# A change to a kernel

A Trainium2 kernel in raw Bass. Each change is traced through the code before it is run; then its result is given, and at the end why.

## The inputs

From the reference program:

~~~python
D_MODEL = 1024
BATCH = 1
SEQ = 512
DEPTH = 2
GRID_W = 64
Q_BLOCK = 128
NORM_EPS = 1e-6
ROPE_THETA = 10000.0
HY_D = 256
HY_ORDER = 2
HY_EMB = 33
HY_BANDS = (HY_EMB - 1) // 2
HY_FILTER_HIDDEN = 64
HY_DECAY_TARGET = 1e-2
HY_FAST_DECAY_PCT = 0.3
HY_SLOW_DECAY_PCT = 1.5
GQA_HEADS = 8
GQA_KV_HEADS = 2
GQA_HEAD_DIM = 64
MLA_HEADS = 4
MLA_Q_RANK = 256
MLA_KV_RANK = 128
MLA_NOPE_DIM = 64
MLA_ROPE_DIM = 32
MLA_V_DIM = 64
D_MIX = HY_D + GQA_HEADS * GQA_HEAD_DIM + MLA_HEADS * MLA_V_DIM
D_FF = 2816
IN_SPLITS = ((HY_ORDER + 1) * HY_D, GQA_HEADS * GQA_HEAD_DIM, GQA_KV_HEADS * GQA_HEAD_DIM,
             GQA_KV_HEADS * GQA_HEAD_DIM, MLA_Q_RANK, MLA_KV_RANK, MLA_ROPE_DIM)
D_IN = 1952
kernel_name = 'hybrid_hyena_gqa_mla_encoder'
F32 = jnp.float32
~~~

The reference program's inputs, by name, type and shape:

~~~text
x: float32 [1, 512, 1024]
mix_pre_norm: float32 [2, 1024]
w_in: float32 [2, 1024, 1952]
hy_conv_w: float32 [2, 3, 768]
hy_conv_b: float32 [2, 768]
hy_filt_w1: float32 [2, 33, 64]
hy_filt_b1: float32 [2, 64]
hy_filt_freq1: float32 [2, 64]
hy_filt_w2: float32 [2, 64, 64]
hy_filt_b2: float32 [2, 64]
hy_filt_freq2: float32 [2, 64]
hy_filt_w3: float32 [2, 64, 1024]
hy_skip: float32 [2, 2, 256]
gqa_q_norm: float32 [2, 64]
gqa_k_norm: float32 [2, 64]
mla_q_a_norm: float32 [2, 256]
mla_w_uq: float32 [2, 256, 384]
mla_kv_a_norm: float32 [2, 128]
mla_w_ukv: float32 [2, 128, 512]
hy_out_norm: float32 [2, 256]
gqa_out_norm: float32 [2, 512]
mla_out_norm: float32 [2, 256]
w_out: float32 [2, 1024, 1024]
mix_post_norm: float32 [2, 1024]
ffn_pre_norm: float32 [2, 1024]
w_up: float32 [2, 1024, 5632]
ffn_conv_w: float32 [2, 3, 5632]
ffn_conv_b: float32 [2, 5632]
w_down: float32 [2, 2816, 1024]
ffn_post_norm: float32 [2, 1024]
~~~

## The kernel

This version passes the check below. Parts that the changes do not touch are left out, as marked.

~~~python
from contextlib import ExitStack
import concourse.bass as bass
import numpy as np
from concourse import mybir
F32 = mybir.dt.float32
F32R = mybir.dt.float32r
ACT = mybir.ActivationFunctionType
ALU = mybir.AluOpType
AX = mybir.AxisListType
P = 128
DM, T, DEPTH = 1024, 512, 2
DC = DM // P
TC = T // P
GRID_W = 64
EPS = 1e-6
HD, HEMB, HHID = 256, 33, 64
GH, GKV, GD = 8, 2, 64
MH, MQR, MKVR, MN, MR, MV = 4, 256, 128, 64, 32, 64
MD = MN + MR
DFF = 2816
FC = DFF // P
D_IN = 3 * HD + GH * GD + 2 * GKV * GD + MQR + MKVR + MR
# ... lines 23 to 25 left out
C_K = C_Q + GH * GD // P
# ... lines 27 to 32 left out
I_OUT = WIN
I_UP = I_OUT + DC
I_DOWN = I_UP + 2 * FC
DOWN_PARTS = [(0, FC % ITEM)] + [(k, ITEM) for k in range(FC % ITEM, FC, ITEM)]
ITEMS = I_DOWN + DC * len(DOWN_PARTS)
assert DEPTH == 2 and DEPTH * HHID == P
assert I_OUT % 2 == 0 and I_UP % 2 == 0 and I_DOWN % 2 == 0 and ITEMS % 2 == 0
FOURTH = [I_UP + 2, ITEMS + I_UP + 2]
def third(lay, n):
    lay, n = lay + n // ITEMS, n % ITEMS
    return n in (2, I_OUT + DC - 1, I_UP + 3, ITEMS - 1 if lay < DEPTH - 1 else LAST)
def freed(lay, n):
    lay, n = lay + n // ITEMS, n % ITEMS
    g = lay * ITEMS + n
    if n in (4, I_OUT + DC - 1, I_UP + 1, I_UP + 3, I_UP + 4, I_UP + 5, ITEMS - 1) or (lay > 0 and n == 1):
        return g - 1
    if lay == DEPTH - 1 and n == LAST:
        return g - 1
    if n == 2:
        return g
    return g + 1
def split(lay, n):
# ... lines 55 to 61 stand in the diff
    return 2 * (c + 1) if q == 0 else (2 * q + half) * DC + c + 1
PM = {}
_at = 0
for _name, _n in (("mix_pre", DC), ("hy_w", 18), ("hy_b", 6), ("skip", 4), ("mqa", 2), ("mkva", 1),
                  ("g_out", DC), ("mix_post", DC), ("ffn_pre", DC), ("ffn_post", DC), ("gq", 1), ("gk", 1)):
    PM[_name] = _at
    _at += _n
PM_A = _at
PM["ffn_w0"], PM["ffn_w1"], PM["ffn_w2"], PM["ffn_b"] = P, P + 2 * FC, 2 * P, 2 * P + 2 * FC
PM_ROWS = [PM_A, 4 * FC, 4 * FC]
# ... lines 72 to 83 left out
def build(nc, a, out):
    ctx = ExitStack()
    with ctx:
# ... lines 87 to 111 left out
        nm = sb("nm", [P, 2, TC])
        st = sb("st", [P, TC, 5])
        with ExitStack() as s:
            gh = sb("gh", [P, DC, T], F32R, s)
            gl = sb("gl", [P, DC, T], F32R, s)
        tsum = sb("tsum", [P, 2, 2, T])
        probT3 = sb("probT3", [P, TC, T])
        probT0 = sb("probT0", [P, TC, T])
        mqf = sb("mqf", [P, MH, T])
        with ExitStack() as s:
            tb = sb("tb", [P, DC, T], F32, s)
            xout = sb("xout", [P, TC, DM], F32, s)
        with ExitStack() as s:
            fh = sb("fh", [P, FC, T], F32R, s)
            fl = sb("fl", [P, FC, T], F32R, s)
            gact = sb("gact", [P, T], F32, s)
            fprod = sb("fprod", [P, T], F32, s)
        with ExitStack() as s:
            xio = sb("xio", [P, TC, DM], F32, s)
# ... lines 131 to 139 left out
        qf = sb("qf", [P, GH // 2, T])
# ... lines 141 to 145 left out
        vg = sb("vg", [P, TC, GKV * GD])
# ... lines 147 to 170 left out
        with ExitStack() as s:
            with ExitStack() as s2:
# ... lines 173 to 177 left out
                uqr = sb("uqr", [P, 2, MH * MD], F32, s2)
                uqh = sb("uqh", [P, 2, MH * MD], F32R, s2)
                uql = sb("uql", [P, 2, MH * MD], F32R, s2)
# ... lines 181 to 185 left out
            mkf = sb("mkf", [P, MH, T], F32, s)
            mv = sb("mv", [P, TC, MH * MV], F32, s)
            probT1 = sb("probT1", [P, TC, T], F32, s)
            qpe = sb("qpe", [P, T], F32, s)
            krs = sb("krs", [P, T], F32, s)
            diag = sb("diag", [P, 2, T], F32R, s)
            q2c = sb("q2c", [P, T], F32R, s)
# ... lines 193 to 199 stand in the diff
        ps = ctx.enter_context(nc.psum_tensor("ps", [P, 8, T], F32))
        S = {}
        for name in (
                "ident_in", "fconst_in", "fw2_in", "const_in", "x_in0", "x_in1", "x_in2", "x_in3", "pre_in", "par_in", "w3_in",
                "filt_in", "tab_in", "mla_in", "raw0", "raw1", "z_in", "sw_in0", "sw_in1", "kr_in", "mk_in", "mq_in", "out_sem",
                "raw_ok", "const_ok", "x_tr", "x_first", "fst_tr", "pre_tr", "pre_ok", "par_tr", "par_ok", "f_mm", "f_arg", "f_sin",
                "hi_ready", "lo_ready", "z_hi", "z_lo", "pe_item",
                "x_new", "gh_ready", "gl_ready", "xsq", "xsq_used", "xstat", "rbc_ready",
                "y_half", "ysq", "ysq_used", "ycopy", "stat_post", "rms_post", "t_ready",
# ... lines 209 to 211 left out
                "q2hi", "q2lo", "m_hi", "n_tile", "nmax", "shift", "s_tile", "p_ready", "summed", "pv", "den_mm", "den_inv",
                "y_pair", "q_roped",
                "mhi", "mlo", "b7_full", "b7_free",
                "gsq", "gsq_used", "gstat", "gstd", "y_norm", "ygh", "ygl",
                "f_evac", "f_conv1", "f_conv", "f_gelu", "f_prod", "f_hi", "f_lo",
                "xt_tr", "xt_copy", "g_in", "y_done", "y_sq", "y_gain", "r_inv", "o_done", "dve_self", "act_self"):
            S[name] = sem(name)
        dve_self = S["dve_self"]
# ... lines 220 to 230 stand in the diff
        GROUPS = [(uc, 0, 2, 0), (qf, 0, 4, 2), (cq, 0, 2, 6)]
        B7 = [("n", 0), ("n", 1), ("pe", 0), ("k", 0), ("k", 1)] + [("v", i) for i in range(TC)]
        B7_FIRST = {1: 0, 2: 2, 4: 3, 7: 6, 8: 7}
        B7_SECOND = {1: 1, 4: 4, 6: 5, 8: 8}
        B7_ORDER = [("item", 0), ("item", 1), ("item", 2), ("den", 0), ("item", 3), ("item", 4), ("den", 1), ("group", 0),
                    ("item", 5), ("item", 6), ("den", 2), ("item", 7), ("item", 8), ("den", 3), ("group", 1), ("den", 4),
                    ("den", 5), ("group", 2)]
        HEADS = GH + MH
        PAIRS = HEADS // 2
        N_TILES = HEADS * TC
        S_BANK = lambda h, sc: 2 + (h * TC + sc) % 3
        N_BANK = lambda h, qc: (h * TC + qc) % 2
        assert N_TILES % 3 == 0 and N_TILES % 2 == 0
        SCALE = MD ** -0.5
        @block.sync
        def _(sp):
# ... lines 247 to 252 left out
            def item(lay, n, src, tiles=ITEM, cols=P):
# ... lines 254 to 256 left out
                dst = raw[:, slot, :].rearrange("p (c n) -> p c n", n=P)[:, 0:tiles, 0:cols]
# ... lines 258 to 268 left out
            def x_quarter(i):
                cols = slice(i * DM // 4, (i + 1) * DM // 4)
                sp.dma_start(xio[:, :, cols], tok[:, :, cols]).then_inc(S[f"x_in{i}"], 16)
# ... lines 272 to 277 left out
            for i, n in enumerate(("hy_filt_b1", "hy_filt_freq1", "hy_filt_b2", "hy_filt_freq2")):
# ... lines 279 to 284 left out
            for l in range(DEPTH):
                at = slice(l * HHID, (l + 1) * HHID)
                sp.dma_start(fw2[at, at], a["hy_filt_w2"][l]).then_inc(S["fw2_in"], 16)
            item(0, 1, w_in[0:1, :, :, P:2 * P])
            g0 = PM["g_out"]
            rows = [(PM["hy_w"], 0, a["hy_conv_w"].rearrange("l k n -> l (k n)")),
# ... lines 291 to 295 left out
                    (0, 1, a["ffn_conv_w"][:, 0, :]), (2 * FC, 1, a["ffn_conv_w"][:, 1, :]),
                    (0, 2, a["ffn_conv_w"][:, 2, :]), (2 * FC, 2, a["ffn_conv_b"])]
# ... lines 298 to 315 left out
            for lay in range(DEPTH):
                if lay:
                    item(lay, 2, w_in[lay:lay + 1, :, :, 2 * P:3 * P])
                    sp.wait_ge(S["rms_post"], 4 * lay)
# ... lines 320 to 335 left out
                for c in range(2):
                    sp.dma_start(uqr[:, c, 0:MH * MN].rearrange("p (h n) -> p h n", h=MH), uq[c, :, :, 0:MN]
                                 ).then_inc(S["mla_in"], 16)
                    for half in range(2):
                        at, n0 = MH * (MN + half * MR // 2), MN + half * MR // 2
# ... lines 341 to 358 left out
                for hh in range(MH):
                    sp.dma_start(mkf[MN:MD, hh, :], kr[MN:MD, :]).then_inc(S["mk_in"], 16)
# ... lines 361 to 363 left out
                sp.wait_ge(S["mk_in"], (lay + 1) * 16 * MH)
# ... lines 365 to 373 left out
                if lay == DEPTH - 1:
                    for kk in range(FC):
                        item(lay, I_DOWN + kk, a["w_down"][lay:lay + 1, kk * P:(kk + 1) * P, :].rearrange("o p (c n) -> o p c n", n=P))
                    sp.wait_ge(S["f_prod"], DEPTH * FC)
# ... lines 378 to 389 left out
            for tt in range(TC):
                for dh in range(2):
                    sp.wait_ge(S["o_done"], 2 * tt + dh + 1)
                    sp.dma_start(res[:, tt, dh * T:(dh + 1) * T], xres[2 * tt + dh]).then_inc(S["out_sem"], 16)
            sp.wait_ge(S["out_sem"], 16 * DC)
        @block.gpsimd
        def _(pool):
# ... lines 397 to 407 left out
            def add(lay, b):
                for half in range(2):
                    for c in range(DC):
# ... lines 411 to 414 left out
                        nc.gpsimd.tensor_tensor(x, x, tb[:, c, HALF[half]], ALU.add).then_inc(S["x_new"], 1)
# ... lines 416 to 419 left out
            for lay in range(DEPTH):
# ... lines 421 to 423 left out
                def q_lo(h):
                    half = h % 2
                    rows, other = slice(half * GD, (half + 1) * GD), slice((1 - half) * GD, (2 - half) * GD)
                    pool.wait_ge(S["q2hi"], lay * GH + h + 1)
                    nc.gpsimd.tensor_tensor(Q2[h % 3][other, :], qf[rows, h // 2, :], Q2[h % 3][rows, :].bitcast(F32),
                                            ALU.subtract).then_inc(S["q2lo"], 1)
                def shift(h):
                    pool.wait_ge(S["nmax"], lay * N_TILES + (h + 1) * TC)
                    if h >= 2:
                        pool.wait_ge(S["s_tile"], lay * N_TILES + (h - 1) * TC)
                    nc.gpsimd.tensor_tensor(diag[:, h % 2, :].rearrange("p (c n) -> p c n", c=TC),
                                            ident[:].unsqueeze(1).to_broadcast([P, TC, P]),
                                            nm[:, h % 2, :].unsqueeze(2).to_broadcast([P, TC, P]),
# ... lines 437 to 439 left out
                pool.wait_ge(S["q2lo"], lay * GH + 1)
                q_lo(1)
                pool.wait_ge(S["q2lo"], lay * GH + 2)
                lo(lay * ITEMS + I_OUT, 0)
                shift(0)
                pool.wait_ge(S["shift"], lay * HEADS + 1)
                q_lo(2)
                pool.wait_ge(S["q2lo"], lay * GH + 3)
                for h in range(1, HEADS):
                    shift(h)
                    if 2 <= h < GH - 1:
                        pool.wait_ge(S["shift"], lay * HEADS + h + 1)
                        q_lo(h + 1)
                        pool.wait_ge(S["q2lo"], lay * GH + h + 2)
                    if h == GH - 1:
                        lo(lay * ITEMS + I_OUT + 1, 1)
                for n in range(I_OUT + 2, I_UP + 1, 2):
# ... lines 457 to 462 left out
                for n in range(I_UP + 2, ITEMS + 1 if lay < DEPTH - 1 else LAST, 2):
                    for slot in range(2):
                        if n + slot != I_UP + 2:
# ... lines 466 to 469 left out
        def _(act):
            A = nc.scalar.activation
            def hi(lay, n, slot):
                g = lay * ITEMS + n
                act.wait_ge(S[f"raw{slot}"], 16 * (g // 2 + 1 - (0 if slot else sum(z < g for z in FOURTH))))
                act.wait_ge(S["pe_item"], freed(lay, n))
                A(xh[:] if third(lay, n) else wh[:, slot, :], raw[:, slot, :], ACT.Copy).then_inc(S["hi_ready"], 1)
# ... lines 477 to 486 left out
            def prep(q, off, half, cs):
                cols = HALF[half]
                for c in cs:
                    act.wait_ge(S["x_new"], chunk(q, half, c))
                    A(gh[:, c, cols], xT[:, c, cols], ACT.Copy, scale=pm[:, bass.ds(off + c, 1)]
                      ).then_inc(S["gh_ready"], 1)
            def prep_squares(q, lay, n):
                for c in range(DC):
                    if c == 4:
                        hi(lay, n + 1, (n + 1) % 2)
                    if c >= 2:
                        act.wait_ge(S["xsq_used"], q * DC + c - 1)
                    A(ps[:, SQ_BANKS[q % 2][c % 2], :], xT[:, c, :], ACT.Square).then_inc(S["xsq"], 1)
            def prep_root(q):
                act.wait_ge(S["xstat"], q + 1)
                inverse_root(rbc[:], std[:], ps[:, SQ_BANKS[q % 2][0], :], DM).then_inc(S["rbc_ready"], 1)
            def ysquare(lay, b, m):
# ... lines 504 to 511 stand in the diff
                    act.wait_ge(S["ysq_used"], (lay * 2 + b) * (DC - 1) + m - 1)
                    act.wait_ge(S["y_half"], lay * 2 + b + 1)
                else:
                    act.wait_ge(S["pe_item"], lay * ITEMS + (I_UP if b == 0 else ITEMS) + 2)
                A(sq[:, m % 2, HALF[half]], ps[:, LAST_BANK[b][half], HALF[half]], ACT.Square).then_inc(S["ysq"], 1)
            def post(lay, b, half):
                act.wait_ge(S["stat_post"], (lay * 2 + b) * 2 + half + 1)
                inverse_root(rr[:, 0, HALF[half]], std[:, HALF[half]], ps[:, STAT_BANK[b], HALF[half]], DM
                             ).then_inc(S["rms_post"], 1)
            def new_stream(lay, b, n):
# ... lines 522 to 528 left out
                hi(lay, n, n % 2)
                prep(q, off, 1, range(DC))
                prep_squares(q, lay, n)
                if b == 0:
                    hi(lay, n + 2, n % 2)
# ... lines 534 to 537 left out
            def x_copy(c):
                act.wait_ge(S["x_tr"], c + 1)
                A(xT[:, c, :], ps[:, c % 4, :], ACT.Copy).then_inc(S["x_first"], 1)
            def x_scale(c):
                A(gh[:, c, :], ps[:, c % 4, :], ACT.Copy, scale=pm[:, PM["mix_pre"] + c:PM["mix_pre"] + c + 1]
# ... lines 543 to 545 left out
            A(pm[:, PM["mix_pre"]:PM["mix_pre"] + DC], ps[:, 4, 0:DC], ACT.Copy).then_inc(S["pre_ok"], 1)
# ... lines 547 to 550 left out
            for c in range(2, DC):
                x_copy(c)
                x_scale(c)
                if c == 4:
                    hi(0, 0, 0)
                if c == 6:
                    hi(0, 1, 1)
            sines(0)
            for c in range(DC):
# ... lines 560 to 563 left out
                A(ps[:, SQ_BANKS[0][c % 2], :], xT[:, c, :], ACT.Square).then_inc(S["xsq"], 1)
                if c == 3:
                    hi(0, 2, 0)
            for i in range(3 * DEPTH):
                act.wait_ge(S["par_tr"], 3 * (i // 3 + 1))
                first, n = DC if i == 0 else 0, PM_ROWS[i % 3]
                A(pm[:, i * P + first:i * P + n], ps[:, 4 + i // 3, i % 3 * P + first:i % 3 * P + n], ACT.Copy
                  ).then_inc(S["par_ok"], 1)
            hi(0, 3, 1)
# ... lines 573 to 577 left out
            for lay in range(DEPTH):
# ... lines 579 to 598 left out
                def khi():
                    act.wait_ge(S["roped"], lay * 6 + 5)
                    for kv in range(GKV):
                        rows = slice(kv * GD, (kv + 1) * GD)
                        for half in range(2):
                            A(ka[half * GD:(half + 1) * GD, kv, :], cv[rows, 0, :], ACT.Copy, scale=GD ** -0.5).then_inc(S["khi"], 1)
                def q_hi(h):
                    rows = slice((h % 2) * GD, (h % 2 + 1) * GD)
                    if h >= 3:
                        act.wait_ge(S["s_tile"], lay * N_TILES + TC * (h - 2))
                    A(Q2[h % 3][rows, :], qf[rows, h // 2, :], ACT.Copy).then_inc(S["q2hi"], 1)
                def filt_copy(k):
# ... lines 611 to 613 left out
                    A(yt[:, 0, :], ps[:, 4 + 2 * (k % 2), :], ACT.Copy).then_inc(S["fd_copy"], 1)
                def u_copy(o):
                    act.wait_ge(S["ha_mm"], lay * 2 + o + 1)
                    A(ut[:].rearrange("p (b c) d -> p b (c d)", b=2), ps[:, 4:6, :], ACT.Copy).then_inc(S["hu_copy"], 1)
                def e_copy(o):
                    act.wait_ge(S["he_mm"], lay * 2 + o + 1)
                    A(ebuf[:], ps[:, 6:8, :], ACT.Copy).then_inc(S["he_copy"], 1)
                for t in range(WIN):
                    if t >= 3:
                        hi(lay, t + 1, (t + 1) % 2)
# ... lines 624 to 649 left out
                    if t == C_K + 4:
# ... lines 651 to 655 left out
                        for dst, src in ((uqh, uqr), (ukh, ukr)):
                            A(dst[:], src[:], ACT.Copy).then_inc(S["mhi"], 1)
                act.wait_ge(S["h_done"], lay * 2 + 2)
                act.wait_ge(S["nrm"], lay * 7 + 6)
                A(cqh[:], cq[:], ACT.Copy).then_inc(S["mhi"], 1)
# ... lines 661 to 666 left out
                def group_root(g):
                    act.wait_ge(S["gstat"], lay * 3 + g + 1)
                    if g == 2:
                        act.wait_ge(S["y_norm"], lay * DC + GROUPS[1][3])
                    inverse_root(groot[g], cv[:, 0, :], ps[:, 7, :], GROUPS[g][2] * P).then_inc(S["gstd"], 1)
                    act.wait_ge(S["gstd"], lay * 3 + g + 1)
                def group_hi(g):
                    src, _, n, c0 = GROUPS[g]
                    for c in range(n):
                        act.wait_ge(S["y_norm"], lay * DC + c0 + c + 1)
                        A(yh[:, c0 + c, :], src[:, c, :], ACT.Copy).then_inc(S["ygh"], 1)
                def bank7(k):
                    kind, i = B7[k]
                    dst, scale = (mqf, 1.0) if kind == "n" else (mkf, SCALE)
# ... lines 681 to 694 stand in the diff
                    if h >= 4 and sc == 0:
                        act.wait_ge(S["pv"], lay * PAIRS + (h - 4) // 2 + 1)
                        act.wait_ge(S["summed"], lay * HEADS + h - 3)
                    A(probT[h % 4][:, sc, :], ps[:, S_BANK(h, sc), :], ACT.Exp).then_inc(S["p_ready"], 1)
                def inverse(p):
                    act.wait_ge(S["den_mm"], lay * PAIRS + p + 1)
# ... lines 701 to 703 left out
                    act.wait_ge(S["den_inv"], lay * PAIRS + p + 1)
                act.wait_ge(S["pe_item"], lay * ITEMS + I_OUT + 2)
                for h in range(HEADS):
                    exp(h, 0)
                    if h == 0:
# ... lines 709 to 737 stand in the diff
                        group_square(3)
                        group_square(4)
                    if h == 9:
                        act.wait_ge(S["b7_full"], lay * len(B7) + len(B7))
                        group_hi(0)
                    if h == 10:
# ... lines 744 to 752 left out
                group_root(2)
                act.wait_ge(S["s_tile"], (lay + 1) * N_TILES)
                group_hi(2)
                for m in range(DC - 1):
                    act.wait_ge(S["pe_item"], lay * ITEMS + I_OUT + m + 3)
                    hi(lay, I_OUT + m + 2, m % 2)
                    ysquare(lay, 0, m)
                    if m == 2:
                        act.wait_ge(S["z_in"], 16 * (lay + 1))
                        A(zh[:], zraw[:], ACT.Copy).then_inc(S["z_hi"], 1)
                hi(lay, I_UP + 1, 1)
                new_stream(lay, 0, I_UP + 3)
                tables("gelu_apprx_tanh_and_others")
                for j in range(FC):
                    r = lay * FC + j
                    def tap(k):
                        act.wait_ge(S["f_evac"], r * 2 + k + 1)
                        A(cv[:, k, :], pad[:, k, 1:T + 1], ACT.Identity,
# ... lines 771 to 782 stand in the diff
                        act.wait_ge(S["xt_tr"], g + 1)
                        A(xres[g], ps[:, g % 2, :], ACT.Copy).then_inc(S["xt_copy"], 1)
                    act.wait_ge(S["f_prod"], r + 1)
                    A(fh[:, j:j + 1, :], fprod[:].rearrange("p (o t) -> p o t", o=1), ACT.Copy).then_inc(S["f_hi"], 1)
                tables("natural_log_exp_and_others")
                if lay == DEPTH - 1:
                    for n in range(I_DOWN + 3, LAST + 1):
                        hi(lay, n, n % 2)
                    continue
                for m in range(DC):
                    for i in range(len(DOWN_PARTS)):
                        n = I_DOWN + 3 * m + i
                        if (m or i) and (m < DC - 1 or i < 2):
                            hi(lay, n + 2, n % 2)
                    if m < DC - 1:
                        act.wait_ge(S["pe_item"], lay * ITEMS + I_DOWN + 3 * m + 2 + 3)
                        ysquare(lay, 1, m)
                hi(lay, ITEMS + 1, 1)
                new_stream(lay, 1, ITEMS + 2)
                C.join()
            for tt in range(TC):
                s0, s1, part, log, r = (st[:, tt, i:i + 1] for i in range(5))
# ... lines 805 to 808 left out
                C.do(A(part, s0, ACT.Identity, bias=eps[:, 0:1], scale=1.0 / DM))
# ... lines 810 to 813 left out
                C.do(A(log, s1, ACT.Ln, bias=part, scale=1.0 / DM))
# ... lines 815 to 817 left out
        def _(pe):
# ... lines 819 to 822 left out
            pe.sem_inc(S["pe_item"], 2)
            pe.wait_ge(S["ident_in"], 16)
            for c in range(DC):
# ... lines 826 to 830 left out
                for t in range(TC):
# ... lines 832 to 845 left out
                                        ).then_inc(S["par_tr"], 1)
            def x_stat(q):
                pe.wait_ge(S["xsq_used"], q * DC + DC)
                mm(ps[:, SQ_BANKS[q % 2][0], :], ones, acc[:], start=True, stop=True).then_inc(S["xstat"], 1)
            def stat_post(lay, b, half):
# ... lines 851 to 857 stand in the diff
                pe.wait_ge(S["ysq"], (lay * 2 + b) * (DC + 1) + DC + half)
                mm(ps[:, bank, cols], ones, sq[:, (DC - 1) % 2, cols], start=False, stop=True).then_inc(S["stat_post"], 1)
            def weights(lay, n):
                if lay * ITEMS + n in FOURTH:
                    return zh[:], zl[:]
                return (xh[:], xl[:]) if third(lay, n) else (wh[:, n % 2, :], wl[:, n % 2, :])
            def triple(lay, n, k, bank, cols, rh, rl, kx, start, stop):
                h, l = weights(lay, n)
                at = slice(k * P, (k + 1) * P)
                mm(ps[:, bank, cols], h[:, at], rh[:, kx, cols], start=start, stop=False)
                mm(ps[:, bank, cols], h[:, at], rl[:, kx, cols], start=False, stop=False)
                return mm(ps[:, bank, cols], l[:, at], rh[:, kx, cols], start=False, stop=stop)
            def item_ready(lay, n):
                if lay * ITEMS + n in FOURTH:
                    pe.wait_ge(S["z_hi"], lay + 1)
                    pe.wait_ge(S["z_lo"], lay + 1)
                else:
                    pe.wait_ge(S["hi_ready"], split(lay, n))
                    pe.wait_ge(S["lo_ready"], split(lay, n) + 2)
            def last_item(lay, b, n, tile_n, rh, rl, k0, start):
                item_ready(lay, n)
                for half in range(2):
                    for k in range(tile_n):
                        if half and k == 2:
                            stat_post(lay, b, 0)
                        ins = triple(lay, n, k, LAST_BANK[b][half], HALF[half], rh, rl, k0 + k, start and k == 0,
                                     k == tile_n - 1)
                    ins.then_inc(S["pe_item" if half else "y_half"], 1)
                stat_post(lay, b, 1)
            def tiles(lay, n, slot, bank, tile_n, rh, rl, k0, start, stop, cols=P, gate=None, ks=None):
                item_ready(lay, n)
                for k in ks or range(tile_n):
                    if gate:
                        gate(k)
                    w_hi, w_lo = (w[:, k * P:k * P + cols] for w in weights(lay, n))
                    x_hi, x_lo = rh[:, k0 + k, :], rl[:, k0 + k, :]
                    mm(ps[0:cols, bank, :], w_hi, x_hi, start=start and k == 0, stop=False)
                    mm(ps[0:cols, bank, :], w_hi, x_lo, start=False, stop=False)
                    ins = mm(ps[0:cols, bank, :], w_lo, x_hi, start=False, stop=stop and k == tile_n - 1)
                if ks is None or ks[-1] == tile_n - 1:
                    ins.then_inc(S["pe_item"], 1)
            def first_pair():
                item_ready(0, 0)
                for k in range(DC + LAG):
                    if k < DC:
                        pe.wait_ge(S["gh_ready"], chunk(0, 0, k))
                        pe.wait_ge(S["gl_ready"], chunk(0, 0, k))
                        first = triple(0, 0, k, 0, slice(0, T), gh, gl, k, k == 0, k == DC - 1)
                        if k == DC - 1:
                            first.then_inc(S["pe_item"], 1)
                    if k == DC - 2:
                        pe.wait_ge(S["fw2_in"], 16 * DEPTH)
                        pe.wait_ge(S["f_sin"], 1)
                        filt_layer(1)
                    if k == LAG:
                        item_ready(0, 1)
                    if k >= LAG:
# ... lines 915 to 935 stand in the diff
                    pe.wait_ge(S["rbc_ready"], 2 * DEPTH)
                if g >= 2:
                    pe.wait_ge(S["xt_copy"], g - 1)
                for c in range(4):
                    ins = nc.tensor.transpose(ps[:, g % 2, c * P:(c + 1) * P], xT[:, dh * 4 + c, tt * P:(tt + 1) * P], ident[:])
                ins.then_inc(S["xt_tr"], 1)
            def last_down(lay):
                def part(kk, tt, dh):
                    h, l = weights(lay, I_DOWN + kk)
                    bank, rows, cols = 2 * tt + dh, slice(tt * P, (tt + 1) * P), slice(dh * T, (dh + 1) * T)
                    mm(ps[:, bank, :], fh[:, kk, rows], h[:, cols], start=kk == 0, stop=False)
                    mm(ps[:, bank, :], fl[:, kk, rows], h[:, cols], start=False, stop=False)
                    return mm(ps[:, bank, :], fh[:, kk, rows], l[:, cols], start=False, stop=kk == FC - 1)
                def ready(kk):
                    item_ready(lay, I_DOWN + kk)
# ... lines 951 to 965 stand in the diff
                for kk in range(FC - TAIL, FC):
                    ready(kk)
                for tt in range(TC):
                    for dh in range(2):
                        for kk in range(FC - TAIL, FC):
                            ins = part(kk, tt, dh)
                        ins.then_inc(S["y_done"], 1)
            for lay in range(DEPTH):
                def item(t):
                    if 3 <= t < WIN - 2:
                        pe.wait_ge(S["evac"], lay * WIN + (t - 2 if t < 5 else t - 1))
                    cols = min(P, D_IN - t * P)
# ... lines 978 to 982 left out
                    tiles(lay, t, t % 2, W_BANK[t], DC, gh, gl, 0, True, True, cols, gate)
                def filt_taps(j):
                    par_, c = divmod(j, 2)
# ... lines 986 to 1012 left out
                def h_turn(o):
# ... lines 1014 to 1018 left out
                    for j in range(4):
                        par_, c = divmod(j, 2)
                        for cc in range(2):
                            t0 = 2 * P * c + par_
                            at = (j % 2) * HD + cc * P
                            ins = nc.tensor.transpose(ps[:, 4 + j // 2, at:at + P], uc[:, cc, t0:t0 + 2 * P - 1:2], ident[:])
# ... lines 1025 to 1034 left out
                def h_inverse(o):
                    pe.wait_ge(S["h_prod"], lay * 2 + o + 1)
                    for cc in range(2):
                        for par_ in range(2):
                            spec = fa if par_ == 0 else fb
                            for k in range(4):
                                ri, fc = divmod(k, 2)
# ... lines 1042 to 1053 left out
                def peaks(h, tiles_):
                    for qc in tiles_:
                        cols = slice(qc * P, (qc + 1) * P)
# ... lines 1057 to 1059 left out
                        else:
                            pe.wait_ge(S["nmax"], lay * N_TILES + i - 1)
                        if qc == 0 and h < GH:
                            pe.wait_ge(S["q2hi"], lay * GH + h + 1)
                            pe.wait_ge(S["q2lo"], lay * GH + h + 1)
                            if h == 0:
                                pe.wait_ge(S["khi"], lay * 4 + 4)
                        if qc == 0 and h >= GH:
                            pe.wait_ge(S["m_hi"], lay * 2 * MH + 2 * (h - GH) + 2)
# ... lines 1069 to 1073 left out
                def scores(h, sc):
                    i = h * TC + sc
                    bank = S_BANK(h, sc)
                    if i >= 3:
                        pe.wait_ge(S["p_ready"], lay * N_TILES + i - 2)
# ... lines 1079 to 1091 left out
                    if sc == 0:
                        pe.wait_ge(S["shift"], lay * HEADS + h + 1)
                    mm(ps[:, bank, :], ones_r[:], diag[:, h % 2, :], start=False, stop=True).then_inc(S["s_tile"], 1)
# ... lines 1095 to 1144 left out
                def free7(use, i):
# ... lines 1146 to 1150 left out
                    if was == "item":
                        pe.wait_ge(S["b7_free"], lay * len(B7) + n + 1)
# ... lines 1153 to 1161 left out
                def bank7(k):
# ... lines 1163 to 1170 left out
                    if kind in ("n", "pe"):
                        at = i * P if kind == "n" else MH * MN
                        n, last = 0, 5
                        for c in range(2):
                            for w, x in ((uqh, cqh), (uqh, cql), (uql, cqh)):
                                ins = mm(ps[:, 7, :], w[:, c, at:at + P], x[:, c, :], start=(n == 0), stop=(n == last))
                                n += 1
                    elif kind == "k":
                        for n, (w, x) in enumerate(((ukh, ckh), (ukh, ckl), (ukl, ckh))):
                            ins = mm(ps[:, 7, :], w[:, i * P:(i + 1) * P], x[:], start=(n == 0), stop=(n == 2))
                    else:
                        cols = slice(i * P, (i + 1) * P)
                        for n, (w, x) in enumerate(((ckh, ukh), (ckh, ukl), (ckl, ukh))):
                            ins = mm(ps[:, 7, 0:MH * MV], w[:, cols], x[:, MH * MN:], start=(n == 0), stop=(n == 2))
                    ins.then_inc(S["b7_full"], 1)
                def values(p, tiles_):
                    bank = 5 + p % 2
                    if 0 in tiles_:
                        if p == 0:
                            pe.wait_ge(S["evac"], lay * WIN + WIN)
                        elif p == 1:
# ... lines 1192 to 1194 left out
                        if p == GH // 2:
                            pe.wait_ge(S["b7_free"], lay * len(B7) + len(B7))
                        pe.wait_ge(S["p_ready"], lay * N_TILES + (2 * p + 2) * TC)
                    for sc in tiles_:
                        for half in range(2):
                            h = 2 * p + half
                            v = vg[:, sc, (h // 4) * GD:(h // 4 + 1) * GD] if h < GH else mv[:, sc, (h - GH) * MV:(h - GH + 1) * MV]
                            ins = mm(ps[half * GD:(half + 1) * GD, bank, :], v, probT[h % 4][:, sc, :], start=(sc == 0),
                                     stop=(sc == TC - 1))
                    if TC - 1 in tiles_:
                        ins.then_inc(S["pv"], 1)
                def denominators(p):
                    free7("den", p)
                    pe.wait_ge(S["summed"], lay * HEADS + 2 * p + 2)
                    for part in range(2):
                        for half in range(2):
                            ins = mm(ps[half * GD:(half + 1) * GD, 7, :], ones[:, 0:GD], tsum[:, half, part, :],
                                     start=(part == 0), stop=(part == 1))
                    ins.then_inc(S["den_mm"], 1)
                for h in range(HEADS):
                    after = h + 1 < HEADS
# ... lines 1216 to 1242 left out
                values(PAIRS - 1, range(TC))
# ... lines 1244 to 1247 left out
                pe.wait_ge(S["nmax"], (lay + 1) * N_TILES)
                pe.wait_ge(S["p_ready"], (lay + 1) * N_TILES)
                ready = GROUPS[2][3]
                for m in range(2):
                    tiles(lay, I_OUT + m, m, m, DC, yh, yl, 0, True, True, gate=gate_out, ks=range(ready))
                    if m == 0:
                        group(2)
                for m in range(2):
                    tiles(lay, I_OUT + m, m, m, DC, yh, yl, 0, True, True, gate=gate_out, ks=range(ready, DC))
                pe.wait_ge(S["y_pair"], lay * PAIRS + PAIRS)
# ... lines 1258 to 1267 stand in the diff
                    for k in range(2):
                        if j == 1 and k == 0:
                            continue
                        if j >= 3:
                            pe.wait_ge(S["f_evac"], (lay * FC + j - 3) * 2 + k + 1)
                        tiles(lay, j * 2 + (I_UP + k), k, UP_BANK(j, k), DC, gh, gl, 0, True, True,
# ... lines 1274 to 1277 left out
                if lay == DEPTH - 1:
                    last_down(lay)
                    continue
                for m in range(DC):
                    if m == 2:
                        pe.wait_ge(S["f_evac"], lay * 2 * FC + 2 * FC)
                    for i, (k0, n) in enumerate(DOWN_PARTS):
                        last = i == len(DOWN_PARTS) - 1
                        def gate_down(k, k0=k0):
                            if m == 0:
                                pe.wait_ge(S["f_hi"], lay * FC + k0 + k + 1)
                                pe.wait_ge(S["f_lo"], lay * FC + k0 + k + 1)
                        at = I_DOWN + 3 * m + i
                        if m < DC - 1:
                            tiles(lay, at, (3 * m + i) % 2, m, n, fh, fl, k0, i == 0, last, gate=gate_down)
                        elif last:
                            last_item(lay, 1, at, n, fh, fl, k0, False)
# ... lines 1295 to 1301 stand in the diff
                            ins.then_inc(S["pe_item"], 1)
        @block.vector
        def _(dve):
            V = Chain(dve, dve_self)
            tt, ts, stt = nc.vector.tensor_tensor, nc.vector.tensor_scalar, nc.vector.scalar_tensor_tensor
            copy = nc.vector.tensor_copy
            def operand_lo(q, off, c, half=0):
                cols = HALF[half] if q else slice(0, T)
                dve.wait_ge(S["gh_ready"], chunk(q, half, c))
                stt(out=gl[:, c, cols], in0=xT[:, c, cols], scalar=pm[:, bass.ds(off + c, 1)], in1=gh[:, c, cols].bitcast(F32),
# ... lines 1312 to 1319 left out
            def xsum(q):
                for c in range(DC):
                    dve.wait_ge(S["xsq"], q * DC + c + 1)
                    x2 = ps[:, SQ_BANKS[q % 2][c % 2], :]
                    if c == 0:
                        copy(acc[:], x2).then_inc(S["xsq_used"], 1)
                    else:
                        dve.wait_ge(S["xsq_used"], q * DC + c)
# ... lines 1328 to 1335 stand in the diff
                stt(out=tb[:, c, cols], in0=y, scalar=pm[:, bass.ds(gain, 1)], in1=rr[:, 0, cols],
                    op0=ALU.mult, op1=ALU.mult).then_inc(S["t_ready"], 1)
            def own_add(lay, b, c, half, done):
                dve.wait_ge(S["t_ready"], ((lay * 2 + b) * 2 + half) * DC + c + 1)
                x = xT[:, c, HALF[half]]
                tt(x, x, tb[:, c, HALF[half]], ALU.add).then_inc(S[done], 1)
            def new_stream(lay, b):
                q, off = lay * 2 + b + 1, (lay + b) * PML + PM["mix_pre" if b else "ffn_pre"]
                for i in range(2 * DC + 2):
                    if i < 2 * DC:
                        half, c = divmod(i, DC)
                        if c == 0:
                            dve.wait_ge(S["rms_post"], (lay * 2 + b) * 2 + half + 1)
# ... lines 1349 to 1353 left out
            def sine_arg(k):
# ... lines 1355 to 1362 left out
                for part in PI2:
                    V.do(stt(out=x, in0=n, scalar=-part, in1=x, op0=ALU.mult, op1=ALU.add))
# ... lines 1365 to 1376 left out
            for lay in range(DEPTH):
# ... lines 1378 to 1380 left out
                def evac(t, dst, rows=P):
                    dve.wait_ge(S["pe_item"], lay * ITEMS + t + 3)
# ... lines 1383 to 1409 left out
                def spectrum(k):
                    dve.wait_ge(S["fd_copy"], lay * 4 + k + 1)
                    dve.wait_ge(S["fd_mm"], lay * 8 + 2 * k + 2)
                    ri, fc = divmod(k, 2)
# ... lines 1414 to 1417 left out
                def times(x, kk, o, dst):
                    kre = kk[:, 0:1, o, :].to_broadcast([P, 2, T])
# ... lines 1420 to 1480 left out
                def maxima(h):
                    for qc in range(TC):
                        if h >= 2 and qc == 0:
                            dve.wait_ge(S["shift"], lay * HEADS + h - 1)
                        dve.wait_ge(S["n_tile"], lay * N_TILES + h * TC + qc + 1)
                        nc.vector.reduce_max(nm[:, h % 2, qc:qc + 1], ps[:, N_BANK(h, qc), :], AX.X, negate=True
                                             ).then_inc(S["nmax"], 1)
                def row_sums(h):
                    dve.wait_ge(S["p_ready"], lay * N_TILES + (h + 1) * TC)
# ... lines 1490 to 1497 left out
                for t in range(WIN):
# ... lines 1499 to 1550 left out
                    if t == C_V + 3:
                        dve.wait_ge(S["vtr"], lay + 1)
                        copy(vg[:], ps[:, 3, :].rearrange("p (s n) -> p s n", s=TC)).then_inc(S["vcopy"], 1)
# ... lines 1554 to 1590 left out
                def bank7(k):
                    kind, i = B7[k]
                    dve.wait_ge(S["b7_full"], lay * len(B7) + k + 1)
                    low, high = slice(0, MN), slice(MN, 2 * MN)
                    if kind == "pe":
# ... lines 1596 to 1599 left out
                        nc.vector.sem_inc(S["b7_free"], 1)
                        tt(qpe[:], yt[:, 0, :], yt[:, 1, :], ALU.add).then_inc(S["q_roped"], 1)
                        V.join()
                    else:
                        copy(mv[:, i, :], ps[:, 7, 0:MH * MV]).then_inc(S["b7_free"], 1)
                def pair_out(p):
                    dst = qf[:, p, :] if p < GH // 2 else cq[:, p - GH // 2, :]
                    if p < GH // 2:
                        dve.wait_ge(S["q2lo"], lay * GH + 2 * p + 2)
# ... lines 1609 to 1660 left out
                def f_low(j):
                    dve.wait_ge(S["f_hi"], lay * FC + j + 1)
                    tt(fl[:, j:j + 1, :], fprod[:].rearrange("p (o t) -> p o t", o=1),
                       fh[:, j:j + 1, :].bitcast(F32), ALU.subtract).then_inc(S["f_lo"], 1)
                for j in range(FC):
                    r = lay * FC + j
                    def f_evac(k):
                        dve.wait_ge(S["pe_item"], lay * ITEMS + j * 2 + (I_UP + k + 3))
                        tt(pad[:, k, 1:T + 1], ps[:, UP_BANK(j, k), :], rbc[:], ALU.mult).then_inc(S["f_evac"], 1)
# ... lines 1670 to 1685 left out
                    tt(fprod[:], gact[:], cv[:, 1, :], ALU.mult).then_inc(S["f_prod"], 1)
# ... lines 1687 to 1693 left out
            for i in range(TC):
                for dh in range(2):
                    dve.wait_ge(S["y_sq"], 2 * i + dh + 1)
                    if i:
                        dve.wait_ge(S["o_done"], 2 * i + dh - 1)
                    tt(ytmp[dh], ps[:, 2 * i + dh, :], cv[:, dh, :], ALU.mult).then_inc(S["y_gain"], 1)
                dve.wait_ge(S["r_inv"], i + 1)
                for dh in range(2):
                    dve.wait_ge(S["y_gain"], 2 * i + dh + 1)
                    x = xres[2 * i + dh]
                    stt(out=x, in0=ytmp[dh], scalar=st[:, i, 4:5], in1=x, op0=ALU.mult, op1=ALU.add).then_inc(S["o_done"], 1)
def constants():
# ... lines 1706 to 1708 left out
    rows, cols = np.divmod(np.arange(T), GRID_W)
# ... lines 1710 to 1732 left out
    lo, hi = np.log(1e-2) / 1.5, np.log(1e-2) / 0.3
# ... lines 1734 to 1765 left out
~~~

## The check

Each version is built for the chip and then run in the instruction-level simulator with its race detector on. The run must end, and the outputs must be finite and agree with the reference within bounds. A version can fail by a data race, a semaphore race, a deadlock, NaN or inf, wrong values, a read of memory that it has not written, or a refusal by the build. The simulator fills memory that was never written with NaN and refuses most reads of bytes that still belong to an earlier tile.

## Change 1, to the kernel above

~~~diff
--- before.py
+++ after.py
@@ -55,7 +55,7 @@
     g = lay * ITEMS + n
     return g + 1 - sum(z <= g for z in FOURTH)
 LAST = I_DOWN + FC - 1
-TAIL = 3
+TAIL = 2
 assert LAST % 2 == 1
 HALF = [slice(0, T // 2), slice(T // 2, T)]
 def chunk(q, half, c):
@@ -193,7 +193,7 @@
         probT = [probT0[:], probT1[:], uc[:, 2:6, :], probT3[:]]
         Q2 = [q2[:, 0, :], q2[:, 1, :], q2c[:]]
         KMLA = [ka[:, 0, :], kb[:, 0, :], ka[:, 1, :], kb[:, 1, :]]
-        ysave = [[probT0[:, m, :] for m in range(4)] + [y4] for y4 in (vg[:].rearrange("p s n -> p (s n)"), gact[:])]
+        ysave = probT0
         xres = [rope[:, i, :] for i in range(5)] + [w3[:, 0:T], w3[:, T:2 * T], h2[:, 0:T]]
         ytmp = [sq[:, 0, :], sq[:, 1, :]]
         groot = [rbc[:], cv[:, 1, :], rbc[:]]
@@ -220,11 +220,11 @@
         block = ctx.enter_context(nc.Block())
         def one(w, lay):
             return w[bass.ds(lay, 1)]
-        SQ_BANKS = [(2, 6), (0, 1)]
+        SQ_BANKS = [(2, 6), (1, 6)]
         STAT_BANK = [0, 2]
         LAST_BANK = [(DC - 1, 1), (DC - 1, 3)]
         LAG = 4
-        UP_BANK = lambda j, k: 2 + 2 * (j % 3) + k
+        UP_BANK = lambda j, k: 0 if (j, k) == (1, 0) else 2 + 2 * (j % 3) + k
         W_BANK = [0, 1, 3] + [(t - 3) % 2 for t in range(3, WIN - 2)] + [4, 5]
         ROOT_BANK = [2] * 6 + [6]
         SWAP = [rr[:, 1, :], acc[:]]
@@ -504,8 +504,8 @@
                 if m >= 2:
                     act.wait_ge(S["ysq_used"], (lay * 2 + b) * (DC - 1) + m - 1)
                 A(sq[:, m % 2, :], ps[:, m, :], ACT.Square).then_inc(S["ysq"], 1)
-                if m < 5:
-                    A(ysave[b][m], ps[:, m, :], ACT.Copy).then_inc(S["ycopy"], 1)
+                if m < 4:
+                    A(ysave[:, m, :], ps[:, m, :], ACT.Copy).then_inc(S["ycopy"], 1)
             def last_square(lay, b, half):
                 m = DC - 1
                 if half == 0:
@@ -681,14 +681,17 @@
                     act.wait_ge(S["b7_full"], lay * len(B7) + k + 1)
                     A(dst[0:MN, 2 * i, :], ps[0:MN, 7, :], ACT.Copy, scale=scale)
                     A(dst[0:MN, 2 * i + 1, :], ps[MN:2 * MN, 7, :], ACT.Copy, scale=scale).then_inc(S["b7_free"], 1)
-                def mla_hi(i):
+                def mla_keys(i):
+                    if i == 0:
+                        act.wait_ge(S["mk_in"], (lay + 1) * 16 * MH)
+                    act.wait_ge(S["b7_free"], lay * len(B7) + 4 + i // 2)
+                    act.wait_ge(S["s_tile"], lay * N_TILES + TC * (4 + 4 * (i // 2)))
+                    A(KMLA[i][0:MD, :], mkf[0:MD, i, :], ACT.Copy).then_inc(S["m_hi"], 1)
+                def mla_queries(i):
                     h = GH + i
                     if i == 0:
-                        act.wait_ge(S["mk_in"], (lay + 1) * 16 * MH)
                         act.wait_ge(S["mq_in"], (lay + 1) * 16 * 2 * MH)
-                    act.wait_ge(S["b7_free"], lay * len(B7) + 4 + i // 2)
-                    act.wait_ge(S["s_tile"], lay * N_TILES + TC * max(4 + 4 * (i // 2), h - 2))
-                    A(KMLA[i][0:MD, :], mkf[0:MD, i, :], ACT.Copy).then_inc(S["m_hi"], 1)
+                    act.wait_ge(S["s_tile"], lay * N_TILES + TC * (h - 2))
                     A(Q2[h % 3][0:MD, :], mqf[0:MD, i, :], ACT.Copy).then_inc(S["m_hi"], 1)
                 def exp(h, sc):
                     act.wait_ge(S["s_tile"], lay * N_TILES + h * TC + sc + 1)
@@ -709,29 +712,31 @@
                         hi(lay, I_OUT + 1, 1)
                     if h + 2 < GH:
                         q_hi(h + 2)
+                    elif h + 2 < HEADS:
+                        mla_keys(h + 2 - GH)
                     exp(h, 1)
                     if h in B7_FIRST and B7[B7_FIRST[h]][0] in ("n", "k"):
                         bank7(B7_FIRST[h])
                     exp(h, 2)
                     if h == 0:
                         root(6, MKVR)
+                    if h == 6:
+                        group_root(0)
                     if h == HEADS - 1:
                         group_root(1)
                     exp(h, 3)
                     if h in B7_SECOND and B7[B7_SECOND[h]][0] in ("n", "k"):
                         bank7(B7_SECOND[h])
+                    if GH <= h + 2 < HEADS:
+                        mla_queries(h + 2 - GH)
                     if h >= 3 and h % 2:
                         inverse((h - 3) // 2)
                     if h == 1:
                         act.wait_ge(S["nrm"], lay * 7 + 7)
                         A(ckh[:], ckv[:], ACT.Copy).then_inc(S["mhi"], 1)
-                    if GH <= h + 2 < HEADS:
-                        mla_hi(h + 2 - GH)
                     if h == 5:
                         group_square(0)
                         group_square(1)
-                    if h == 6:
-                        group_root(0)
                     if h == 8:
                         act.wait_ge(S["y_pair"], lay * PAIRS + 3)
                         group_square(2)
@@ -771,12 +776,16 @@
                           scale=pm[:, bass.ds(col + j + (PM["ffn_w1"] + k * FC), 1)],
                           bias=pm[:, bass.ds(col + j + (PM["ffn_b"] + k * FC), 1)]).then_inc(S["f_conv1"], 1)
                     tap(0)
-                    if j:
+                    if j == 1:
+                        hi(lay, I_UP + 7, 1)
+                    elif j:
                         hi(lay, j * 2 + (I_UP + 4), 0)
                     tap(1)
                     act.wait_ge(S["f_conv"], r * 2 + 1)
                     A(gact[:], cv[:, 0, :], ACT.Gelu_apprx_tanh).then_inc(S["f_gelu"], 1)
-                    if 0 < j < FC - 1:
+                    if j == 0:
+                        hi(lay, I_UP + 6, 0)
+                    elif 1 < j < FC - 1:
                         hi(lay, j * 2 + (I_UP + 5), 1)
                     if lay == DEPTH - 1 and 4 <= j < 20 and j % 2:
                         g = (j - 4) // 2
@@ -851,7 +860,7 @@
                 bank, cols = STAT_BANK[b], HALF[half]
                 if half == 0:
                     pe.wait_ge(S["ysq_used"], (lay * 2 + b + 1) * (DC - 1))
-                    pe.wait_ge(S["ycopy"], (lay * 2 + b) * 5 + 5)
+                    pe.wait_ge(S["ycopy"], (lay * 2 + b) * 4 + 4)
                 else:
                     pe.wait_ge(S["rms_post"], (lay * 2 + b) * 2 + 1)
                 mm(ps[:, bank, cols], ones, acc[:, cols], start=True, stop=False)
@@ -915,21 +924,22 @@
                         second = triple(0, 1, k - LAG, 1, slice(0, T), gh, gl, k - LAG, k == LAG, k == DC + LAG - 1)
                 second.then_inc(S["pe_item"], 1)
             def first_items(lay, q, n, banks):
-                for i in range(len(banks)):
-                    item_ready(lay, n + i)
-                for half in range(2):
-                    for k in range(DC + 1):
-                        if k < DC:
+                lags = (0, 1, 3)[:len(banks)]
+                for at in range(2 * DC + lags[-1]):
+                    for i, lag in enumerate(lags):
+                        if not 0 <= at - lag < 2 * DC:
+                            continue
+                        half, k = divmod(at - lag, DC)
+                        if half == k == 0:
+                            item_ready(lay, n + i)
+                            if i == 2:
+                                pe.wait_ge(S["rms_post"], 2 * q)
+                        if i == 0:
                             pe.wait_ge(S["gh_ready"], chunk(q, half, k))
                             pe.wait_ge(S["gl_ready"], chunk(q, half, k))
-                            first = triple(lay, n, k, banks[0], HALF[half], gh, gl, k, k == 0, k == DC - 1)
-                            if k == DC - 1 and half:
-                                first.then_inc(S["pe_item"], 1)
-                        if k >= 1:
-                            for i in range(1, len(banks)):
-                                ins = triple(lay, n + i, k - 1, banks[i], HALF[half], gh, gl, k - 1, k == 1, k == DC)
-                                if k == DC and half:
-                                    ins.then_inc(S["pe_item"], 1)
+                        ins = triple(lay, n + i, k, banks[i], HALF[half], gh, gl, k, k == 0, k == DC - 1)
+                        if half and k == DC - 1:
+                            ins.then_inc(S["pe_item"], 1)
             def turn_stream(g):
                 tt, dh = divmod(g, 2)
                 if g == 0:
@@ -951,15 +961,11 @@
                     pe.wait_ge(S["f_hi"], lay * FC + kk + 1)
                     pe.wait_ge(S["f_lo"], lay * FC + kk + 1)
                 pe.wait_ge(S["xt_copy"], DC)
-                for kk in range(2):
+                for kk in range(FC - TAIL):
                     ready(kk)
-                    for dh in range(2):
-                        part(kk, 0, dh)
-                pe.wait_ge(S["f_evac"], (lay + 1) * 2 * FC)
-                for kk in range(FC - TAIL):
-                    if kk >= 2:
-                        ready(kk)
-                    for tt in range(1 if kk < 2 else 0, TC):
+                    for tt in (0, 2, 3, 1):
+                        if kk == 0 and tt:
+                            pe.wait_ge(S["f_evac"], (lay + 1) * 2 * FC - {2: 4, 3: 2, 1: 0}[tt])
                         for dh in range(2):
                             ins = part(kk, tt, dh)
                     ins.then_inc(S["pe_item"], 1)
@@ -1258,10 +1264,10 @@
                 pe.wait_ge(S["gstd"], lay * 3 + 3)
                 for m in range(2, DC - 1):
                     tiles(lay, I_OUT + m, m % 2, m, DC, yh, yl, 0, True, True)
-                pe.wait_ge(S["ycopy"], lay * 2 * 5 + 5)
+                pe.wait_ge(S["ycopy"], lay * 2 * 4 + 4)
                 last_item(lay, 0, I_OUT + DC - 1, DC, yh, yl, 0, True)
                 def gate_up(k):
-                    if k == 2:
+                    if k == 0:
                         x_stat(lay * 2 + 1)
                 first_items(lay, lay * 2 + 1, I_UP, (UP_BANK(0, 0), UP_BANK(0, 1), UP_BANK(1, 0)))
                 for j in range(1, FC):
@@ -1295,7 +1301,7 @@
                         else:
                             item_ready(lay, at)
                             if i == 0:
-                                pe.wait_ge(S["ycopy"], (lay * 2 + 1) * 5 + 5)
+                                pe.wait_ge(S["ycopy"], (lay * 2 + 1) * 4 + 4)
                             for k in range(n):
                                 for half in range(2):
                                     ins = triple(lay, at, k, LAST_BANK[1][half], HALF[half], fh, fl, k0 + k, i == k == 0, False)
@@ -1328,8 +1334,8 @@
                         tt(acc[:], acc[:], x2, ALU.add).then_inc(S["xsq_used"], 1)
             def step(lay, b, c, half):
                 cols = HALF[half]
-                if c < 5:
-                    y = ysave[b][c][:, cols]
+                if c < 4:
+                    y = ysave[:, c, cols]
                 else:
                     y = ps[:, c if c < DC - 1 else LAST_BANK[b][half], cols]
                 gain = lay * PML + PM["ffn_post" if b else "mix_post"] + c
~~~

### Trace

1. Hunks in order.
- `TAIL` goes from 3 to 2 (`last_down` split).
- `ysave` becomes `probT0` with four chunks.
- `SQ_BANKS[1]` goes from (0, 1) to (1, 6).
- `UP_BANK(1, 0)` goes from bank 4 to bank 0.
- `ysquare` copies m < 4, and `step` reads c < 4 from it.
- `mla_hi` splits into `mla_keys` and `mla_queries`. `group_root(0)` moves before `exp(6, 3)`.
- `hi` for items I_UP+6 and I_UP+7 moves earlier around j = 0 and j = 1.
- The `ycopy` waits go from 5 to 4 per block.
- `first_items` gets lags 0, 1, 3 and a `rms_post` wait.
- `last_down` runs tt in the order 0, 2, 3, 1, with split `f_evac` waits.
- `gate_up` calls `x_stat` at k == 0.

2. `ycopy` counts. ACT increments for m = 0..3 only, so each block gives 4. The waits are `(lay*2+b)*4+4`, `lay*2*4+4` and `(lay*2+1)*4+4`. For lay 1, b 0 the needed total is 12 and `1*2*4+4 = 12`. They agree. The last layer has no b = 1 block.

3. Chunk 4 of y now stays in PSUM bank 4 until `step(lay, b, 4, half)` reads it on the Vector engine. Who overwrites bank 4 before that? For b = 0 the old `UP_BANK(1, 0)` was 2+2 = 4, written by `first_items`; it is now 0. Item (1, 1) uses bank 5, as before. It is issued in the j = 1, k = 1 pass, after all of `first_items`, which needs `gh_ready` chunks of both halves. Those depend on `x_new`, which depends on `t_ready` for every chunk, so bank 5's reads, and bank 4's, are finished. Bank 4 has no other writer among banks 2, 3 and 0. For b = 1 the next layer's first items use banks left out at this call, but W_BANK begins 0, 1, 3, so bank 4 is not among them.

4. Bank 0 as `UP_BANK(1, 0)`. Users of bank 0 at this time: `STAT_BANK[0] = 0`, read by `post(lay, 0, half)` on ACT, and y chunk 0, which `ycopy` has moved out. The new wait is `pe.wait_ge(S["rms_post"], 2 * q)` with q = lay*2+1. `post` increments twice per block, at `(lay*2+b)*2+half`. After block 0 of layer 0 the total is 2, and q = 1 gives 2. For layer 1, q = 3 gives 6: three blocks make 6. Correct. Does `inverse_root` increment once, on its last instruction, after reading the bank? The body is left out; the chain reads the bank first and ends in `rr`, so the read is before the increment.
For the call with b = 1 the banks are left out, but if three are passed, q = 2 gives 4, which is met. Does the wait deadlock? `rms_post` for half 1 needs `stat_post` half 1, issued at the end of `last_item`, before `first_items`. Good.

5. `SQ_BANKS[1] = (1, 6)`, used at odd q, that is, after b = 0. Previously squares went to banks 0 and 1; LAST_BANK[0] is (7, 1), so bank 1 holds y chunk 7, half 1. `prep_squares` writes bank 1 on ACT after `prep(q, off, 1, range(DC))`, which waits for `x_new` of all chunks, hence for all steps. Bank 6 holds y chunk 6, read by `step` c = 6, also finished by then. So both are free at the first square. Next, who uses bank 6 afterwards? `UP_BANK(2, 0) = 2+4 = 6` is written by PE at j = 2, k = 0. Squares use bank 1 for even c and bank 6 for odd c. `acc` collects them through `xsq_used`. `x_stat(q)` waits `xsq_used >= q*DC+DC` and writes bank `SQ_BANKS[1][0] = 1`. `gate_up` runs in the j = 2, k = 0 tile, at its inner k == 0, before its first matmul, on the in-order PE queue, so the j = 2 write comes after the reads of bank 6. `prep_root` reads bank 1; in the last layer the next users of bank 1 are the `turn_stream` transposes, bank `g % 2`, gated for g = 0 by `rbc_ready >= 2*DEPTH`.

6. Bank 0 collides with `turn_stream` too: g = 0 writes bank 0 in the last layer. The item in bank 0 is (1, 0), read by the Vector `f_evac(0)` of j = 1. `turn_stream` starts at or after j about 4 (ACT copies at j = 5, g = 0). Its PE call site is left out. Before j = 4, k = 0, PE waits `f_evac >= (lay*FC+1)*2+1`, then k = 1 waits `(lay*FC+1)*2+2`, so j = 1 is evacuated if the call is at j ≥ 4. ACT's copies use `4 <= j < 20`, so a matching PE loop is expected there.

7. Bank reuse by j = 4: `2+2*(4%3) = 4`. The wait at j = 4 for `f_evac` of j = 1 suffices. j = 1, k = 0 has `continue`, since it is done in `first_items`. `f_evac` for j = 1 reads `UP_BANK(1, 0) = 0`, via the same lambda, after `pe_item >= lay*ITEMS + I_UP + 5`, the I_UP+2 item. The Vector read requires item order: in `first_items` items complete in lag order 0, 1, 3, so `pe_item` increments stay in item order.

8. `gate_up` at k == 0 moves `x_stat` earlier on PE. Does it deadlock? `x_stat` waits on eight squares, which need ACT `prep_squares`. At c == 4 ACT runs `hi(lay, I_UP+4, 0)` (n+1 with n = I_UP+3). I_UP+4 is in `freed`'s list, so `freed` is g−1, needing `pe_item >= lay*ITEMS + I_UP + 3`. With the initial 2, that is item I_UP+0 done. `first_items` supplies it. Earlier `hi(lay, I_UP+3, 1)` before `prep(…, 1, …)`: `freed` is g−1 = I_UP+2, so items through I_UP−1 done; met by `last_item`. After the squares comes `hi(lay, I_UP+5, 1)`, `freed` I_UP+4: item I_UP+1 done. All come from `first_items`, before the j = 1, k = 1 tile. In the gate's tile, j = 2, k = 0, the tile's own `item_ready` for I_UP+4 precedes the gate. No cycle.

9. `first_items` reads gl for i = 1, 2 later than i = 0, so they are gated. Three accumulation groups are in separate banks. Each half starts a new group in the same bank with `k == 0`: the half-1 start clears bits of the bank, but half 0 is closed. Half by lag: (at−lag) divmod, each bank in order. Sound. At the last trip at = 18, only i = 2 runs, k = 7, half = 1.
FOURTH item I_UP+2 uses `zh`/`zl`, gated by `item_ready` at i = 2. `z_hi` is made at m == 2 of the out phase. Good.

10. `hi` order: I_UP+6 at j = 0 and I_UP+7 at j = 1; then j = 2 gives I_UP+8 and I_UP+9. Previously j = 1 gave I_UP+6 and I_UP+7. Sequence kept. `hi(I_UP+6)` at j = 0 comes after `gelu` 0: `freed` g+1 needs item I_UP+4 done. PE item I_UP+4 (j = 2, k = 0) has bank 6 free and no `f_evac` wait since j < 3. Its `hi` and lo are done. Bank 7 at I_UP+5 is free likewise. `hi(I_UP+7)` needs I_UP+5 done; same. At j = 1 it sits before `tap(1)`, without reliance on ACT's later work. At FC−1, 1 < j < FC−1 keeps the old bound.

11. `mla_keys` and `mla_queries`: `m_hi` totals two per head, so `peaks` waits `2*(h-GH)+2`, met after queries i. Keys i come in iteration h = 6+i before queries. Keys wait `s_tile >= 4*(4+4*(i//2))`: i = 0 gives 16, heads 0..3; i = 2 gives 32, heads 0..7, at iteration 8 where `exp(8, 0)` already passed s_tile 33. `b7_free >= 4+i//2`: at h = 6, B7 indices 0..3 are needed; index 3 is at B7_FIRST[4]. At h = 8, i = 2 needs 5 (index 4), done in B7_SECOND[4]. `mk_in` follows the Sync queue's copy, which needs index 2 (Vector). At h = 6 it can be met without ACT.
`mla_queries(0)` at h = 6 comes after `exp(6, 3)`, waiting s_tile 4*6 = 24, which is met. Q2[8%3 = 2] was last read by head 5. Fine. The `max` removed was covered: keys carry the first term.

12. `group_root(0)` now precedes `exp(6, 3)`. It waits `gstat >= lay*3+1`. `gstat` follows PE's ("group", 0), in B7_ORDER after ("den", 1) and before ("item", 5), whose ACT evacuation is not needed (index 5 is a "v" item). "den" 1 needs `inverse(0)`'s evacuation: `inverse` p = (h−3)//2, so p = 0 at h = 3, p = 1 at h = 5. Group 0 needs bank 7 free of den 1, i.e. `den_inv` 2, done at h = 5. Squares are made at h = 5.

13. Where does PE issue group 0? The lines 1216 to 1242 are left out. If it issues it at h = 6 behind something needing `p_ready` of `exp(6, 3)`, ACT would block. PE's `scores` run ahead by up to three tiles, waiting `p_ready` i−2: score tile (7, 2), i = 30, needs p_ready 28 = `exp(6, 3)`. Whether group 0 precedes that is unprinted. PE's `values(3)` needs p_ready 32. No printed line closes or breaks this.

14. `last_down`, kk = 0: tt = 0 uses banks 0 and 1 after `xt_copy`. tt = 2 uses banks 4 and 5, waiting all minus 4. f_evac users: j = 21 (21%3 = 0) banks 2, 3; j = 20 banks 6, 7; j = 19 banks 4, 5. FC = 22. Minus 4 covers j ≤ 19: banks 4 and 5 free. Minus 2 covers j = 20: tt = 3, banks 6 and 7 free. Zero covers tt = 1, banks 2 and 3. Exact.
`ready(kk)` keeps the last kk order. `pe_item` per kk counts 20 items. TAIL = 2: the last two items 20, 21 must stay resident, slot n%2 or xh by `third(LAST)`; `hi` for LAST = I_DOWN+21 frees at g−1. With 20 increments, `freed` I_DOWN+20 needs items through I_DOWN+17: met. I_DOWN+20's `freed` g+1 needs item I_DOWN+18: increment 19, met. The last printed loop waits nothing beyond.

15. `ysave` on `probT0[:, m, :]`: the same bytes as before for m < 4. `y4` freed vg and gact, so no new space.

16. Bank 4 with `ysquare` at b = 1: PE `tiles(..., m, ...)` writes bank m, chunk 4 read on ACT for the square and on Vector for `step`, ordered by `rms_post`. The wait for bank STAT_BANK[1] = 2 and bank 3 half uses chunks 2, 3, saved under 4 copies. Good.

17. Forecast: no fault follows from the printed lines. The riskiest new access is bank 0 for I_UP+2, closed by `pe.wait_ge(S["rms_post"], 2 * q)`. The residual doubt is the unprinted PE placement of group 0 against the moved `group_root(0)`, which could only deadlock. The version is expected to pass.

Verdict before the run: it passes the check (chance of passing: 77 in 100).

### Result

The version passed the check. It also gave the right result on a Trainium2 chip.

## Why change 1 passed

A near version failed with a data race:

~~~text
PsumBankConflict: PSUM bank conflict (core 0): PE WRITE(ps) and the earlier DVE READ(ps) both use PSUM bank 2, partitions 0-31, and nothing orders them: the earlier instruction is DVE instruction #953 and engine PE is only synchronized with DVE instructions through #946.
Prior Instruction I-11978 : DVE TensorTensor wait:S[pe_item]>=161 out=[dt.float32@pad_set+1:[[1028, 128], [1, 512]]] in=[dt.float32@ps_set+1024:[[4096, 128], [1, 512]], dt.float32@rbc_set:[[512, 128], [1, 512]]] op=AluOpType.mult  update:S[f_evac]++1
[cut]
~~~

From that version to this one:

~~~diff
--- before.py
+++ after.py
@@ -964,7 +964,7 @@
                 for kk in range(FC - TAIL):
                     ready(kk)
-                    for tt in (0, 3, 1, 2):
+                    for tt in (0, 2, 3, 1):
                         if kk == 0 and tt:
-                            pe.wait_ge(S["f_evac"], (lay + 1) * 2 * FC - (0 if tt == 2 else 2))
+                            pe.wait_ge(S["f_evac"], (lay + 1) * 2 * FC - {2: 4, 3: 2, 1: 0}[tt])
                         for dh in range(2):
                             ins = part(kk, tt, dh)
~~~

The place where it could most easily break is the first pass of `last_down`, where PE opens accumulation groups in banks that the Vector engine may still be evacuating. With FC = 22, `UP_BANK` puts j = 19 in banks 4 and 5, j = 20 in 6 and 7, j = 21 in 2 and 3. `part` writes banks `2 * tt + dh`. In the last layer `f_evac` ends at 88, so the line with `{2: 4, 3: 2, 1: 0}[tt]` waits for 84, 86 and 88 before tt = 2, 3 and 1. Each wait covers exactly the reader of those banks.

The near version waited for 86 before tt = 3 and tt = 1, and for 88 only before tt = 2. Banks 2 and 3 of tt = 1 could then be written before j = 21 was evacuated. Its message names a DVE read of bank 2 that increments `f_evac` (I-11978), and says PE is synchronized only through #946. The PE instruction is not named; it is likely the first `part(0, 1, 0)`.

The rule is the PSUM page's: two engines on one bank and quadrant need ordering, since the hardware does not arbitrate. The message reports the same conflict. The passing version also ran correctly on the chip.

The trace in hindsight. The forecast was right. Step 14 decided it: it derived which j holds each bank pair, and that the margins 4, 2 and 0 are exact, which is the arithmetic the near version got wrong.

One clause of step 11 does not follow from the printed lines: that `mk_in` needs B7 index 2. That entry is ("pe", 0), made from `uqh` and `cqh` into `qpe` and counted by `q_roped`, so it is the query part; the copies that raise `mk_in` read `kr`. The forecast did not depend on it.

Steps 4 (the body of `inverse_root`), 6 (the call site of `turn_stream`) and 13 (PE's placement of group 0) rested on left-out lines. The passing run settles step 13's doubt in the simulator: the moved `group_root(0)` did not deadlock. It reported no fault at the other two. The chip result was also right, which does not show that every ordering there is safe.

To carry over. When a change reorders the first writes into PSUM banks, map each bank to its last reader through the bank formula and compare that reader's semaphore count with the wait placed just before the write.
